# Two-layer transformer with convolution, RWKV-style recurrence and attention branches, then feed-forward

A Trainium2 kernel in raw Bass, and a series of changes to it. Each change is traced through the code, then its result is given.

The kernel runs two layers over 768 tokens held channel-major in SBUF, with context and sequence segments side by side. SP streams weight slabs into two slots, while the tensor, scalar and vector engines run each phase as hand-written programs that share eight PSUM banks and one arena of SBUF columns. In the recurrence phase, the three compute engines loop over four head pairs: each prepares its operands, walks six 128-token blocks in two directions, and then reads the result out. The class `Count` turns layer, pass and step into the semaphore value to await, `phase_barrier_in` separates the stages of a head pair, and `phase_barrier` separates the phases.

## The inputs

The reference program's inputs, by name, type and shape:

~~~text
x: float32 [1, 512, 1024]
c: float32 [1, 1024]
ctx: float32 [1, 256, 1024]
c_ctx: float32 [1024]
w_ada: float32 [2, 1024, 6144]
b_ada: float32 [2, 6144]
norm_g: float32 [2, 4, 1024]
w_in: float32 [2, 1024, 7936]
conv_w: float32 [2, 3, 512]
rwkv_mu: float32 [2, 2, 1664]
rwkv_w0: float32 [2, 2, 512]
rwkv_w2: float32 [2, 2, 64, 512]
rwkv_a0: float32 [2, 2, 512]
rwkv_a2: float32 [2, 2, 64, 512]
rwkv_kk: float32 [2, 512]
rwkv_ka: float32 [2, 512]
rwkv_rk: float32 [2, 8, 64]
rwkv_g2: float32 [2, 128, 512]
lnx_g: float32 [2, 512]
lnx_b: float32 [2, 512]
na_rpb: float32 [2, 8, 15, 31]
w_up: float32 [2, 3, 512, 1024]
w_o: float32 [2, 1024, 1024]
w_ffn_in: float32 [2, 1024, 5632]
w_ffn_out: float32 [2, 2816, 1024]
~~~

## The kernel

This version passes the check below. Parts that the changes do not touch are left out, as marked.

~~~python
import math
from contextlib import ExitStack
import numpy as np
import concourse.bass as bass
from concourse import mybir
D, SEQ, CTX, DEPTH, MIX, HD, FF = 1024, 512, 256, 2, 512, 64, 2816
P = 128
T = CTX + SEQ
GW, GR = 64, SEQ // 64
NROW, NCOL = 8, 16
KD, KM, NJ = D // P, MIX // P, FF // P
HP = MIX // P
CHUNK = 64
NBLK = T // P
SEGS = [(0, CTX), (CTX, T)]
DSEG = [[(0, CTX), (CTX, T)], [(SEQ, T), (0, SEQ)]]
QCOLS = 16
KCOLS = 32
KEY0 = [0, 8, 24, 32]
VCOL0 = [0, 16, 8, 24, 40, 32, 48]
VARIANT = [0, 1, 1, 2]
RPB = (2 * NROW - 1) * (2 * NCOL - 1)
RPB_PAD = 16
BX = 48
DECAY = math.exp(-0.5)
EPS, LN_EPS = 1e-6, 64e-5
V_NG, V_CW, V_MU, V_MUL, V_W0, V_A0 = 0, 32, 44, 68, 70, 78
V_KK, V_KA, V_RK, V_LG, V_LB, V_BA = 86, 90, 94, 98, 102, 106
NV = V_BA + 48
def constants():
# ... lines 31 to 46 left out
    resets = [np.broadcast_to(tok % CHUNK != 0, (P, T)), np.broadcast_to(tok % CHUNK != CHUNK - 1, (P, T))]
    rwkv = np.concatenate(gram + [lows, ups] + resets, 1).astype(np.float32)
    tt = np.arange(SEQ)
    freq = 10000.0 ** (-np.arange(16, dtype=np.float32) / 16)
# ... lines 51 to 60 left out
    attn = np.concatenate([np.cos(ang), np.sin(ang) * sign] + neg, 1).astype(np.float32)
    return glob, rwkv, attn
class Count:
    def __init__(self, sem, passes=1, per=1, primed=0):
        self.sem, self.passes, self.per, self.primed = sem, passes, per, primed
        self.total = primed + passes * per
    def ready(self, use, i, k=1):
        return i * self.per + (use * self.total + self.primed + k)
    def free(self, use, i, k=1):
        return i * self.per + (use * self.total + k)
def program(nc, a, debug=None):
    F = mybir.dt.float32
    ALU = mybir.AluOpType
    ACT = mybir.ActivationFunctionType
    AX = mybir.AxisListType.X
    ctx = ExitStack()
    with ctx:
        def sb(name, n):
            return ctx.enter_context(nc.sbuf_tensor(name, [P, n], F))
        def sem(name):
            return ctx.enter_context(nc.semaphore(name))
        glob = sb("glob", 4 * P)
        IDENT, MEAN_D, SAME, PERM = [glob[:, j * P:(j + 1) * P] for j in range(4)]
# ... lines 84 to 91 left out
        NA_ = 9216 + 25600
        arena = sb("arena", NA_)
        bank = [ctx.enter_context(nc.psum_tensor(f"bank{i}", [P, 512], F)) for i in range(8)]
        RES = resid[:, :].rearrange("p (k t) -> p k t", k=KD)
        HX = hx[:, :].rearrange("p (k t) -> p k t", k=KD)
        CIN = cin[:, :].rearrange("p (k s) -> p k s", s=2)
        MOD = mod[:, :].rearrange("p (j s) -> p j s", s=2)
        DER = der[:, :].rearrange("p (n k s) -> p n k s", n=4, s=2)
        class Carve:
            def __init__(self, at):
                self.at = at
            def __call__(self, n):
                self.at += n
                assert self.at <= NA_, self.at
                return arena[:, self.at - n:self.at]
        BR = arena[:, 0:3 * HP * T].rearrange("p (n k t) -> p n k t", n=3, k=HP)
        WS0 = 3 * HP * T
        norm_ws = Carve(NA_ - 5 * T)
        NSQ = [norm_ws(T), norm_ws(T)]
        NRS = norm_ws(T)
        NTMP = [norm_ws(T), norm_ws(T)]
# ... lines 113 to 119 left out
        ada_prod = Count(sem("ada_products"), 12)
        ada_copy = Count(sem("ada_copied"), 12, primed=1)
        ada_scales = sem("ada_scales")
        sq_made = Count(sem("squares_made"), 8)
        sq_used = Count(sem("squares_used"), 8)
        rs_made = sem("rms_made")
        ap_scaled = Count(sem("norm_scaled"), 4, 2)
        ap_shift = Count(sem("norm_shifted"), 4, 2, primed=2)
        segs_of = lambda l, all_tokens=False: [0, 1] if (l == 0 or all_tokens) else [1]
        nbar = {}
        PHASES = 10
        TOTAL_BARRIERS = PHASES * DEPTH
        def phase_barrier(e, name):
            nbar[name] = nbar.get(name, 0) + 1
            e.drain().then_inc(phase_end, 1)
            e.wait_ge(phase_end, 4 * nbar[name])
        LOADS = []
# ... lines 137 to 150 left out
        def wait_slab(pe, l, name, i, s):
            pe.wait_ge(slab_full[s], i * 16 + (first_pass[l, name] + 1) * 16)
        def block(n_in_slab, idx):
            s, j = divmod(idx, n_in_slab)
            return slots[s][:, j * P:(j + 1) * P]
        def products(outs, blocks, rhs, segs):
            for s in segs:
                for k, w in enumerate(blocks):
                    last = nc.tensor.matmul(outs[s], w, rhs(k, s), start=(k == 0), stop=(k == len(blocks) - 1))
            return last
        def hx_rhs(k, s):
            return HX[:, k, SEGS[s][0]:SEGS[s][1]]
        def pair(i, width=(CTX, SEQ)):
            return [bank[i][:, 0:width[0]], bank[i + 1][:, 0:width[1]]]
        def sync_program(sp):
            for l in range(DEPTH):
                for name, passes, cols in LOADS:
                    with sp.Fori(0, passes) as i:
                        for s in range(2):
                            sp.wait_ge(slab_used, i * 2 + (2 * first_pass[l, name] + s + 1))
                            sp.dma_start(slots[s][:, 0:cols], a[name][l, bass.ds(i * 2 + s, 1), :, :].rearrange("a p n -> p (a n)"))\
                              .then_inc(slab_full[s], 16)
# ... lines 173 to 185 left out
        def ada_dve(dve, l):
            dve.wait_ge(s_wload, 16 * (l + 1))
            dve.sem_inc(ada_copy.sem, 1)
            with dve.Fori(0, 12) as i:
                dve.wait_ge(ada_prod.sem, ada_prod.ready(l, i))
# ... lines 191 to 193 left out
            dve.drain()
            for n, (part, is_scale) in enumerate([(1, True), (2, False), (4, True), (5, False)]):
                g = vec[:, V_NG + n * KD:V_NG + (n + 1) * KD].unsqueeze(2).to_broadcast([P, KD, 2])
                nc.vector.scalar_tensor_tensor(out=DER[:, n], in0=MOD[:, part * KD:(part + 1) * KD, :], scalar=1.0 if is_scale else 0.0,
# ... lines 198 to 210 left out
        def stats_pe(pe, use, segs):
            for k in range(KD):
                pe.wait_ge(sq_made.sem, sq_made.ready(use, k))
                for s in segs:
                    last = nc.tensor.matmul(pair(0)[s], MEAN_D, NSQ[k % 2][:, SEGS[s][0]:SEGS[s][1]], start=(k == 0), stop=(k == KD - 1))
                last.then_inc(sq_used.sem, 1)
        def norm_dve(dve, use, half, segs):
            lo = SEGS[segs[0]][0]
            dve.wait_ge(rs_made, 2 * use + 1)
            with dve.Fori(0, KD // 2) as i:
                for b in range(2):
                    dve.wait_ge(ap_shift.sem, ap_shift.free(use, i, b + 1))
                    nc.vector.tensor_tensor(NTMP[b][:, lo:T], RES[:, bass.ds(i * 2 + b, 1), lo:T].rearrange("p a t -> p (a t)"), NRS[:, lo:T], ALU.mult)\
                      .then_inc(ap_scaled.sem, 1)
        def norm_act(act, use, half, segs):
            act.sem_inc(ap_shift.sem, 2)
            with act.Fori(0, KD // 2) as i:
                for b in range(2):
# ... lines 229 to 246 left out
        conv_prod = Count(sem("conv_products"), HP, 3)
        cg_copied = Count(sem("conv_c_gate_copied"), HP, 1, primed=1)
        z_made = Count(sem("conv_z_made"), HP, 1, primed=1)
        conv_made = Count(sem("conv_made"), HP, 1, primed=1)
        cw = Carve(WS0)
        ZP = cw(T + 3)
        CG, CA = cw(T), cw(T)
        ZSEG = [(1, 1 + CTX), (2 + CTX, 2 + T)]
# ... lines 255 to 264 left out
        def conv_act(act, l):
            act.sem_inc(cg_copied.sem, 1)
            with act.Fori(0, HP) as i:
                act.wait_ge(conv_prod.sem, conv_prod.ready(l, i, 2))
                act.wait_ge(z_made.sem, z_made.free(l, i))
                for s in segs_of(l):
                    last = nc.scalar.activation(CG[:, SEGS[s][0]:SEGS[s][1]], pair(2)[s], ACT.Copy)
                last.then_inc(cg_copied.sem, 1)
        def conv_dve(dve, l):
            nc.vector.memset(ZP, 0.0)
            dve.drain()
            dve.sem_inc(z_made.sem, 1)
            dve.sem_inc(conv_made.sem, 1)
            with dve.Fori(0, HP) as i:
                dve.wait_ge(cg_copied.sem, cg_copied.ready(l, i))
# ... lines 280 to 298 left out
                last.then_inc(conv_made.sem, 1)
        rw = Carve(2 * HP * T)
        RC = rw(2 * 256 + 2 * 6 * P + 2 * T)
        GMASK = [RC[:, 0:256], RC[:, 256:512]]
        LOWER = [RC[:, 512 + j * P:512 + (j + 1) * P] for j in range(6)]
        UPPER = [RC[:, 512 + (6 + j) * P:512 + (7 + j) * P] for j in range(6)]
        KEEP = [RC[:, 512 + 12 * P:512 + 12 * P + T], RC[:, 512 + 12 * P + T:512 + 12 * P + 2 * T]]
        RW_N = 512 + 12 * P + 2 * T
        ZL = rw(T + 3)
        LD = rw(2 * T).rearrange("p (d t) -> p d t", d=2)
        SG, GT, BONUS = rw(T), rw(T), rw(T)
        DD = [rw(NBLK * 5 * P).rearrange("p (b o t) -> p b o t", b=NBLK, o=5) for _ in range(2)]
        YD = rw(2 * T).rearrange("p (d t) -> p d t", d=2)
        DC = rw(2 * 2 * NBLK).rearrange("p (d c) -> p d c", d=2)
        ARZ = [rw(512).rearrange("p (h o t) -> p h o t", h=2, o=2) for _ in range(2)]
        BKC = [rw(512).rearrange("p (c o t) -> p c o t", c=2, o=2) for _ in range(2)]
        alias = rw.at
        ZR = [rw(T + 3) for _ in range(3)]
        TMP = [rw(T) for _ in range(8)]
        end_a = rw.at
        rw.at = alias
        STG = [rw(640).rearrange("p (o t) -> p o t", o=5) for _ in range(2)]
        VT = [rw(P) for _ in range(2)]
        NAK = [[rw(512).rearrange("p (h o t) -> p h o t", h=2, o=2) for _ in range(2)] for _ in range(2)]
        XX = [rw(512).rearrange("p (x h t) -> p x h t", x=2, h=2) for _ in range(2)]
        T1 = [rw(256).rearrange("p (h t) -> p h t", h=2) for _ in range(2)]
        WR = [rw(256).rearrange("p (h o j) -> p h o j", h=2, o=2) for _ in range(2)]
        ZQ = [rw(256).rearrange("p (o h j) -> p o h j", o=2, h=2) for _ in range(2)]
        GS = [rw(P) for _ in range(2)]
        MH = [rw(256).rearrange("p (c t) -> p c t", c=2) for _ in range(2)]
        HDD = [rw(256).rearrange("p (c t) -> p c t", c=2) for _ in range(2)]
        ST = [rw(P) for _ in range(2)]
        DCS = [rw(2) for _ in range(2)]
        rw_tables = sem("rwkv_tables_loaded")
        lora_prod = sem("lora_products")
        lora_copy = sem("lora_copied")
        lora_mix = sem("lora_mixed")
        lora_act = sem("lora_activated")
        hp_prod = Count(sem("head_products"), HP, 4)
        hp_copy = Count(sem("head_copied"), HP, 2)
        pre_prod = Count(sem("prep_products"), HP, 2 * 3)
        pre_act = Count(sem("prep_activations"), HP, 2 * 4)
        pre_dve = Count(sem("prep_vector"), HP, 2 * 4)
        NPE, NDV, NAC = 16, 15, 5
        blk_pe = [Count(sem(f"block_products_{n}"), HP * NBLK, NPE) for n in ("fwd", "bwd")]
        blk_dve = [Count(sem(f"block_vector_{n}"), HP * NBLK, NDV, primed=1) for n in ("fwd", "bwd")]
        blk_act = [Count(sem(f"block_copies_{n}"), HP * NBLK, NAC) for n in ("fwd", "bwd")]
        post_dve = Count(sem("readout_vector"), HP, 2)
        post_pe = Count(sem("readout_products"), HP, 2)
        post_act = Count(sem("readout_activations"), HP, 2)
        def lora_pe(pe, l):
            for t in range(2):
                wait_slab(pe, l, "w_lora", 0, t)
                products(pair(2 * t), [slots[t][:, k * P:(k + 1) * P] for k in range(KD)], hx_rhs, [0, 1]).then_inc(lora_prod, 1)
            nc.tensor.drain().then_inc(slab_used, 2)
        def lora_act_(act, l):
            act.wait_ge(lora_mix, 3 * l + 1)
            act.wait_ge(lora_prod, 2 * l + 1)
            for s in range(2):
                nc.scalar.activation(ZL[:, ZSEG[s][0]:ZSEG[s][1]], pair(0)[s], ACT.Copy)
            act.drain().then_inc(lora_copy, 1)
            act.wait_ge(lora_prod, 2 * l + 2)
            for s in range(2):
                nc.scalar.activation(SG[:, SEGS[s][0]:SEGS[s][1]], pair(2)[s], ACT.Sigmoid)
            for d in range(2):
                act.wait_ge(lora_mix, 3 * l + 2 + d)
                last = nc.scalar.activation(LD[0:64, d, :], LD[0:64, d, :], ACT.Tanh)
            last.then_inc(lora_act, 1)
        def mix_ops(dve, Z, mu, d, out):
            off = -1 if d == 0 else 1
            for s in range(2):
                (z0, z1), (o0, o1) = ZSEG[s], DSEG[d][s]
                nc.vector.tensor_tensor(out[:, o0:o1], Z[:, z0 + off:z1 + off], Z[:, z0:z1], ALU.subtract)
            dve.drain()
            for s in range(2):
                (z0, z1), (o0, o1) = ZSEG[s], DSEG[d][s]
                last = nc.vector.scalar_tensor_tensor(out=out[:, o0:o1], in0=out[:, o0:o1], scalar=mu, in1=Z[:, z0:z1], op0=ALU.mult, op1=ALU.add)
            return last
        def lora_dve(dve, l):
            for z in [ZL] + ARZ_FLAT:
                nc.vector.memset(z, 0.0)
            dve.drain().then_inc(lora_mix, 1)
            dve.wait_ge(lora_copy, l + 1)
            for d in range(2):
                mix_ops(dve, ZL, vec[:, V_MUL + d:V_MUL + d + 1], d, LD[:, d, :]).then_inc(lora_mix, 1)
            nc.vector.tensor_scalar(OMKA, vec[:, V_KA:V_KA + HP], -1.0, 1.0, ALU.mult, ALU.add)
        ARZ_FLAT = [x.rearrange("p h o t -> p (h o t)") for x in ARZ + BKC]
        omka = sb("omka", HP)
        OMKA = omka[:, :]
        def blocked(x):
            return x.rearrange("p (b t) -> p b t", b=NBLK)
        def heads_pe(pe, l, hp):
            wait_slab(pe, l, "w_heads", hp, 0)
            for t in range(3):
                if t == 1:
                    wait_slab(pe, l, "w_heads", hp, 1)
                products(pair(2 * t), [block(14, t * KD + k) for k in range(KD)], hx_rhs, [0, 1]).then_inc(hp_prod.sem, 1)
            products(pair(6), [block(14, 26)], lambda k, s: SG[:, SEGS[s][0]:SEGS[s][1]], [0, 1]).then_inc(hp_prod.sem, 1)
            pe.wait_ge(hp_copy.sem, hp_copy.ready(l, hp, 1))
            for d in range(2):
                if d == 1:
                    pe.wait_ge(pre_act.sem, pre_act.ready(l, hp, 2 + 1))
                w = block(14, 24 + d)
                for rows, b in ((slice(0, 64), 0), (slice(64, 128), 2)):
                    for s in range(2):
                        o0, o1 = DSEG[d][s]
                        last = nc.tensor.matmul(pair(b)[s], w[rows], LD[rows, d, o0:o1], start=True, stop=True)
                last.then_inc(pre_prod.sem, 1)
                pe.wait_ge(pre_act.sem, pre_act.ready(l, hp, 4 * d + 2))
                for s in range(2):
                    o0, o1 = DSEG[d][s]
                    last = nc.tensor.matmul(pair(4)[s], SAME, TMP[6][:, o0:o1], start=True, stop=True)
                last.then_inc(pre_prod.sem, 1)
                pe.wait_ge(pre_dve.sem, pre_dve.ready(l, hp, 4 * d + 3))
                pe.wait_ge(hp_copy.sem, hp_copy.ready(l, hp, 2))
                for s in range(2):
                    o0, o1 = DSEG[d][s]
                    last = nc.tensor.matmul(pair(6)[s], SAME, TMP[6][:, o0:o1], start=True, stop=True)
                last.then_inc(pre_prod.sem, 1)
            nc.tensor.drain().then_inc(slab_used, 2)
        def heads_act(act, l, hp):
            act.wait_ge(zr_clear.sem, zr_clear.ready(l, hp))
            for t in range(3):
                act.wait_ge(hp_prod.sem, hp_prod.ready(l, hp, t + 1))
                for s in range(2):
                    nc.scalar.activation(ZR[t][:, ZSEG[s][0]:ZSEG[s][1]], pair(2 * t)[s], ACT.Copy)
            act.drain().then_inc(hp_copy.sem, 1)
            act.wait_ge(hp_prod.sem, hp_prod.ready(l, hp, 4))
            for s in range(2):
                nc.scalar.activation(GT[:, SEGS[s][0]:SEGS[s][1]], pair(6)[s], ACT.Copy)
            act.drain().then_inc(hp_copy.sem, 1)
# ... lines 430 to 453 left out
        def heads_dve(dve, l, hp):
            mu = lambda d, o: vec[:, bass.ds(hp + (V_MU + (d * 3 + o) * HP), 1)]
            for z in ZR:
                nc.vector.memset(z, 0.0)
            dve.drain().then_inc(zr_clear.sem, 1)
            dve.wait_ge(hp_copy.sem, hp_copy.ready(l, hp, 1))
            for d in range(2):
                if d == 1:
                    dve.wait_ge(pre_act.sem, pre_act.ready(l, hp, 4))
                for o in range(3):
                    mix_ops(dve, ZR[o], mu(d, o), d, TMP[o])
                dve.drain()
                nc.vector.tensor_scalar(TMP[7], TMP[1], vec[:, bass.ds(hp + V_KK, 1)], None, ALU.mult).then_inc(pre_dve.sem, 1)
                nc.vector.tensor_copy(DD[d][:, :, 4, :], blocked(TMP[2]))
                dve.wait_ge(pre_act.sem, pre_act.ready(l, hp, 4 * d + 1))
                sl = slice(None) if d == 0 else slice(None, None, -1)
                nc.vector.tensor_tensor_scan(TMP[4][:, sl], KEEP[d][:, sl], TMP[3][:, sl], 0.0, ALU.mult, ALU.add)
                dve.drain()
                nc.vector.tensor_tensor(E3, TMP[4], TMP[3], ALU.subtract)
                dve.wait_ge(pre_prod.sem, pre_prod.ready(l, hp, 3 * d + 2))
                for s in range(2):
                    o0, o1 = DSEG[d][s]
                    nc.vector.tensor_scalar(TMP[6][:, o0:o1], pair(4)[s], 1e-24, None, ALU.max)
                dve.drain().then_inc(pre_dve.sem, 1)
                nc.vector.tensor_scalar(TMP[3], TMP[5], vec[:, bass.ds(hp + V_KA, 1)], omka[:, bass.ds(hp, 1)], ALU.mult, ALU.add)
                dve.drain()
                nc.vector.tensor_tensor(TMP[1], TMP[1], TMP[3], ALU.mult)
                dve.wait_ge(pre_act.sem, pre_act.ready(l, hp, 4 * d + 3))
                nc.vector.tensor_tensor(TMP[7], TMP[7], TMP[6], ALU.mult)
                dve.drain()
                nc.vector.scalar_tensor_tensor(out=TMP[6], in0=TMP[0], scalar=vec[:, bass.ds(hp + V_RK, 1)], in1=TMP[1], op0=ALU.mult, op1=ALU.mult)\
                  .then_inc(pre_dve.sem, 1)
                nc.vector.tensor_tensor(DD[d][:, :, 3, :], blocked(TMP[1]), blocked(E2), ALU.mult)
                nc.vector.tensor_tensor(DD[d][:, :, 1, :], blocked(TMP[0]), blocked(TMP[4]), ALU.mult)
                nc.vector.scalar_tensor_tensor(out=DD[d][:, :, 0, :], in0=blocked(TMP[7]), scalar=-1.0, in1=blocked(E3), op0=ALU.mult, op1=ALU.mult)
                nc.vector.tensor_tensor(TMP[5], TMP[7], TMP[5], ALU.mult)
                dve.drain()
                nc.vector.tensor_tensor(DD[d][:, :, 2, :], blocked(TMP[5]), blocked(E2), ALU.mult)
                dve.wait_ge(pre_prod.sem, pre_prod.ready(l, hp, 3 * d + 3))
                for s in range(2):
                    (o0, o1), (c0, c1) = DSEG[d][s], SEGS[s]
                    dst = BONUS[:, c0:c1] if d == 0 else TMP[6][:, c0:c1]
                    nc.vector.tensor_tensor(dst, pair(6)[s], TMP[2][:, o0:o1], ALU.mult)
                dve.drain()
                if d == 1:
                    nc.vector.tensor_tensor(BONUS, BONUS, TMP[6], ALU.add)
                dve.drain().then_inc(pre_dve.sem, 1)
            for d in range(2):
                nc.vector.memset(ST[d], 0.0)
        def at_block(d, n):
            return n if d == 0 else (NBLK - 1) - n
        def block_pe(pe, l, it):
            b = lambda d, j: bank[4 * d + j]
            n = [0]
            def step(d, last, k):
                last.then_inc(blk_pe[d].sem, 1)
            def on_dve(d, k):
                pe.wait_ge(blk_dve[d].sem, blk_dve[d].ready(l, it, k))
            def on_act(d, k):
                pe.wait_ge(blk_act[d].sem, blk_act[d].ready(l, it, k))
            for d in range(2):
# ... lines 515 to 518 left out
                rhs = ARZ[d].rearrange("p h o t -> p (h o t)")
                nc.tensor.matmul(b(d, 1)[:, :], STG[d][:, 2, :], rhs, start=True, stop=True)
                step(d, nc.tensor.matmul(b(d, 2)[:, :], STG[d][:, 3, :], rhs, start=True, stop=True), 1)
            for d in range(2):
                on_dve(d, 1)
                on_act(d, 2)
                for h in range(2):
                    nc.tensor.matmul(b(d, 3)[:, h * P:(h + 1) * P], NAK[d][0][:, h, 0, :], IDENT, start=True, stop=True)
                    last = nc.tensor.matmul(b(d, 0)[:, h * P:(h + 1) * P], NAK[d][1][:, h, 0, :], VT[d], start=True, stop=True)
                step(d, last, 2)
            for m in range(1, 6):
                for d in range(2):
                    on_dve(d, 2 * m)
                    for h in range(2):
                        last = nc.tensor.matmul(b(d, 1)[:, h * P:(h + 1) * P], NAK[d][0][:, h, 0, :], XX[d][:, 0, h, :], start=True, stop=True)
                    step(d, last, 2 * m + 1)
                for d in range(2):
                    on_dve(d, 2 * m + 1)
                    for h in range(2):
                        if m < 5:
                            nc.tensor.matmul(b(d, 2)[:, h * P:(h + 1) * P], XX[d][:, 1, h, :], T1[d][:, h, :], start=True, stop=True)
                        last = nc.tensor.matmul(b(d, 2)[:, (2 + h) * P:(3 + h) * P], T1[d][:, h, :], XX[d][:, 1, h, :], start=True, stop=True)
                    step(d, last, 2 * m + 2)
            for d in range(2):
                on_dve(d, 12)
                on_act(d, 3)
                for h in range(2):
                    last = nc.tensor.matmul(b(d, 3)[:, h * P:(h + 1) * P], XX[d][:, 1, h, :], WR[d][:, h].rearrange("p o j -> p (o j)"), start=True, stop=True)
                step(d, last, 13)
            for d in range(2):
                on_act(d, 4)
                for h in range(2):
                    rows = slice(h * HD, (h + 1) * HD)
                    nc.tensor.matmul(b(d, 0)[rows, 0:P], ZQ[d][:, 0, h, :], NAK[d][0][:, h, 1, :], start=True, stop=True)
                    nc.tensor.matmul(b(d, 1)[rows, 0:P], ZQ[d][:, 1, h, :], NAK[d][0][:, h, 1, :], start=True, stop=False, skip_group_check=True)
                    nc.tensor.matmul(b(d, 1)[rows, 0:P], VT[d][:, rows], NAK[d][1][:, h, 1, :], start=False, stop=False, skip_group_check=True)
                z = ZQ[d][:, 0].rearrange("p h j -> p (h j)")
                q = ZQ[d][:, 1].rearrange("p h j -> p (h j)")
                for c in range(2):
                    nc.tensor.matmul(b(d, 2)[:, c * P:(c + 1) * P], z, BKC[d][:, c, 0, :], start=True, stop=True)
                for c in range(2):
                    nc.tensor.matmul(b(d, 3)[:, c * P:(c + 1) * P], BKC[d][:, c, 0, :], q, start=True, stop=False)
                    last = nc.tensor.matmul(b(d, 3)[:, c * P:(c + 1) * P], BKC[d][:, c, 1, :], VT[d], start=False, stop=True)
                step(d, last, 14)
            for j in range(2):
                for d in range(2):
                    c = j if d == 0 else 1 - j
                    cols = slice(c * CHUNK, (c + 1) * CHUNK)
                    on_dve(d, 13 + j)
                    nc.tensor.matmul(b(d, 1)[:, cols], ST[d], GS[d][:, cols], start=False, stop=(j == 1), skip_group_check=True)
                    step(d, nc.tensor.matmul(b(d, 2)[:, j * P:(j + 1) * P], MH[d][:, c, :], ST[d], start=True, stop=True), 15 + j)
        def block_act(act, l, it, n):
            b = lambda d, j: bank[4 * d + j]
            for d in range(2):
                blk = at_block(d, n)
                act.wait_ge(blk_dve[d].sem, blk_dve[d].ready(l, it, 0))
                nc.scalar.activation(DCS[d], DC[:, d, bass.ds(blk * 2, 2)], ACT.Copy)
                nc.scalar.activation(STG[d].rearrange("p o t -> p (o t)"), DD[d][:, bass.ds(blk, 1)].rearrange("p a o t -> p (a o t)"), ACT.Copy)
# ... lines 577 to 601 left out
        def block_dve(dve, l, it):
            b = lambda d, j: bank[4 * d + j]
            def bc(x, n):
                return x.unsqueeze(1).to_broadcast([P, n] + list(x.shape[1:]))
            def on_pe(d, k):
                dve.wait_ge(blk_pe[d].sem, blk_pe[d].ready(l, it, k))
            for d in range(2):
                on_pe(d, 1)
                for j in range(2):
                    last = nc.vector.tensor_tensor(NAK[d][j].rearrange("p h o t -> p h (o t)"), b(d, 1 + j)[:, :].rearrange("p (h t) -> p h t", h=2), bc(GMASK[d], 2), ALU.mult)
                last.then_inc(blk_dve[d].sem, 1)
            for d in range(2):
                on_pe(d, 2)
# ... lines 615 to 618 left out
                xx = XX[d].rearrange("p x h t -> p (x h) t")
                nc.vector.tensor_tensor(xx, xx, bc(IDENT, 4), ALU.add).then_inc(blk_dve[d].sem, 1)
            for m in range(1, 6):
                for d in range(2):
                    on_pe(d, 2 * m + 1)
                    low = LOWER if d == 0 else UPPER
                    nc.vector.tensor_tensor(T1[d], b(d, 1)[:, 0:256].rearrange("p (h t) -> p h t", h=2), bc(low[m], 2), ALU.mult).then_inc(blk_dve[d].sem, 1)
                for d in range(2):
                    on_pe(d, 2 * m + 2)
                    if m < 5:
                        x, ps = XX[d].rearrange("p x h t -> p (x h t)"), b(d, 2)[:, :]
                    else:
                        x, ps = XX[d][:, 1].rearrange("p h t -> p (h t)"), b(d, 2)[:, 256:512]
                    nc.vector.tensor_tensor(x, x, ps, ALU.add).then_inc(blk_dve[d].sem, 1)
            for d in range(2):
                on_pe(d, 14)
# ... lines 635 to 638 left out
                dve.drain()
                nc.vector.tensor_tensor(MH[d], MH[d], bc(IDENT, 2), ALU.add).then_inc(blk_dve[d].sem, 1)
            for j in range(2):
                for d in range(2):
                    c = j if d == 0 else 1 - j
                    on_pe(d, 15 + j)
                    nc.vector.scalar_tensor_tensor(out=ST[d], in0=b(d, 2)[:, j * P:(j + 1) * P], scalar=DCS[d][:, c:c + 1], in1=HDD[d][:, c, :], op0=ALU.mult, op1=ALU.add)\
                      .then_inc(blk_dve[d].sem, 1)
        def readout_pe(pe, l, hp):
            for j, src in enumerate((TMP[0], TMP[2])):
                pe.wait_ge(*( (post_dve.sem, post_dve.ready(l, hp, 1)) if j == 0 else (post_act.sem, post_act.ready(l, hp, 1)) ))
                for s in range(2):
                    last = nc.tensor.matmul(pair(2 * j)[s], SAME, src[:, SEGS[s][0]:SEGS[s][1]], start=True, stop=True)
                last.then_inc(post_pe.sem, 1)
        def readout_act(act, l, hp):
# ... lines 654 to 660 left out
        def readout_dve(dve, l, hp, it_last):
            for d in range(2):
                dve.wait_ge(blk_act[d].sem, blk_act[d].ready(l, it_last, NAC))
            for s in range(2):
                (c0, c1), (o0, o1) = SEGS[s], DSEG[1][s]
                nc.vector.tensor_tensor(TMP[0][:, c0:c1], YD[:, 0, c0:c1], YD[:, 1, o0:o1], ALU.add)
            dve.drain().then_inc(post_dve.sem, 1)
            dve.wait_ge(post_pe.sem, post_pe.ready(l, hp, 1))
            for s in range(2):
                c0, c1 = SEGS[s]
                nc.vector.scalar_tensor_tensor(out=TMP[1][:, c0:c1], in0=pair(0)[s], scalar=-1.0 / HD, in1=TMP[0][:, c0:c1], op0=ALU.mult, op1=ALU.add)
            dve.drain().then_inc(post_dve.sem, 1)
            dve.wait_ge(post_act.sem, post_act.ready(l, hp, 2))
            nc.vector.tensor_tensor(TMP[1], TMP[1], TMP[3], ALU.mult)
            dve.drain()
            nc.vector.tensor_scalar(TMP[1], TMP[1], vec[:, bass.ds(hp + V_LG, 1)], vec[:, bass.ds(hp + V_LB, 1)], ALU.mult, ALU.add)
            dve.drain()
            nc.vector.tensor_tensor(TMP[1], TMP[1], BONUS, ALU.add)
            dve.drain()
            nc.vector.tensor_tensor(BR[:, 1, bass.ds(hp, 1), :].rearrange("p a t -> p (a t)"), TMP[1], GT, ALU.mult)
            dve.drain()
        def rwkv_pe(pe, l):
            lora_pe(pe, l)
            pe.wait_ge(lora_act, l + 1)
            pe.wait_ge(rw_tables, 16 * (l + 1))
            with pe.Fori(0, HP) as hp:
                heads_pe(pe, l, hp)
                phase_barrier_in(pe, l, hp, 0)
                with pe.Fori(0, NBLK) as n:
                    block_pe(pe, l, hp * NBLK + n)
                phase_barrier_in(pe, l, hp, 1)
                readout_pe(pe, l, hp)
                phase_barrier_in(pe, l, hp, 2)
        def rwkv_act(act, l):
            lora_act_(act, l)
            with act.Fori(0, HP) as hp:
                heads_act(act, l, hp)
                phase_barrier_in(act, l, hp, 0)
                with act.Fori(0, NBLK) as n:
                    block_act(act, l, hp * NBLK + n, n)
                phase_barrier_in(act, l, hp, 1)
                readout_act(act, l, hp)
                phase_barrier_in(act, l, hp, 2)
        def rwkv_dve(dve, l):
            lora_dve(dve, l)
            for d in range(2):
                dve.sem_inc(blk_dve[d].sem, 1)
            dve.wait_ge(rw_tables, 16 * (l + 1))
            with dve.Fori(0, HP) as hp:
                heads_dve(dve, l, hp)
                phase_barrier_in(dve, l, hp, 0)
                with dve.Fori(0, NBLK) as n:
                    block_dve(dve, l, hp * NBLK + n)
                phase_barrier_in(dve, l, hp, 1)
                readout_dve(dve, l, hp, hp * NBLK + (NBLK - 1))
                phase_barrier_in(dve, l, hp, 2)
        head_stage = Count(sem("engines_at_head_stage"), HP, 9)
        stages_entered = sem("head_stages_entered")
        def phase_barrier_in(e, l, hp, j):
            e.drain().then_inc(head_stage.sem, 1)
            e.wait_ge(head_stage.sem, head_stage.ready(l, hp, 3 * (j + 1)))
            e.sem_inc(stages_entered, 1)
        at = Carve(WS0)
        AC = at(2 * SEQ + 3 * 256)
        COS, SIN = AC[:, 0:SEQ], AC[:, SEQ:2 * SEQ]
        NEG = [AC[:, 2 * SEQ + j * 256:2 * SEQ + (j + 1) * 256] for j in range(3)]
        QKV = at(12 * T).rearrange("p (j t) -> p j t", j=12)
        QZ = at(2 * 2 * SEQ).rearrange("p (e o q) -> p e o q", e=2, o=2)
        QC = at(2 * CTX).rearrange("p (e q) -> p e q", e=2)
        KR = at(SEQ)
        VS = at(T)
        VA = at(9 * P).rearrange("p (j c) -> p j c", j=9)
        RT = [at(SEQ), at(SEQ)]
        BIAS = at(2 * GR * BX).rearrange("p (e r x) -> p e r x", e=2, r=GR)
        BN = at(2 * 3 * 256).rearrange("p (e v c r) -> p e v c r", e=2, v=3, c=KCOLS)
        SX = [at(512) for _ in range(2)]
        PX = [at(512) for _ in range(2)]
        PT = [at(512) for _ in range(2)]
        SM = [at(4) for _ in range(2)]
        at_tables = sem("attention_tables_loaded")
        bias_load = sem("bias_loaded")
        att_prod = Count(sem("qkv_products"), 3, 4)
        att_copy = Count(sem("qkv_copied"), 3, 4, primed=4)
        a_clear = sem("attention_cleared")
        a_bias = Count(sem("bias_masked"), HP, 1)
        a_biased = Count(sem("bias_used"), HP, 1, primed=1)
        a_stage = Count(sem("attention_staged"), HP, 1)
        a_swap = Count(sem("attention_swapped"), HP, 3)
        a_rot = Count(sem("attention_rotated"), HP, 3)
        def units(l):
            u = [(g, e, True) for g in range(4) for e in range(2)]
            if l == 0:
                u += [(g, e, False) for g in range(2) for e in range(2)]
            return u
        NU = [12, 8]
        u_score = [Count(sem(f"scores_{l}"), HP, NU[l]) for l in range(2)]
        u_prob = [Count(sem(f"probabilities_{l}"), HP, NU[l]) for l in range(2)]
        u_tr = [Count(sem(f"transposed_{l}"), HP, NU[l]) for l in range(2)]
        u_trc = [Count(sem(f"transposed_copied_{l}"), HP, NU[l]) for l in range(2)]
        u_out = [Count(sem(f"attended_{l}"), HP, NU[l]) for l in range(2)]
        u_ctx = [Count(sem(f"context_scores_copied_{l}"), HP, NU[l]) for l in range(2)]
        u_max = [Count(sem(f"maximum_{l}"), HP, NU[l]) for l in range(2)]
        u_exp = [Count(sem(f"exponentials_{l}"), HP, NU[l]) for l in range(2)]
        u_oc = [Count(sem(f"attended_copied_{l}"), HP, NU[l] // 2) for l in range(2)]
        def qkv_pe(pe, l):
            with pe.Fori(0, 3) as i:
                for t in range(4):
                    if t % 2 == 0:
                        wait_slab(pe, l, "w_att", i, t // 2)
                    pe.wait_ge(att_copy.sem, att_copy.free(l, i, t + 1))
                    products(pair(2 * t), [block(16, t * KD + k) for k in range(KD)], hx_rhs, [0, 1]).then_inc(att_prod.sem, 1)
                nc.tensor.drain().then_inc(slab_used, 2)
        def qkv_act(act, l):
            act.sem_inc(att_copy.sem, 4)
            with act.Fori(0, 3) as i:
                for t in range(4):
                    act.wait_ge(att_prod.sem, att_prod.ready(l, i, t + 1))
                    for s in range(2):
                        last = nc.scalar.activation(QKV[:, bass.ds(i * 4 + t, 1), SEGS[s][0]:SEGS[s][1]].rearrange("p a t -> p (a t)"), pair(2 * t)[s], ACT.Copy)
                    last.then_inc(att_copy.sem, 1)
        def col_major(x, reverse=False):
            if reverse:
                x = x[:, ::-1]
            return x.rearrange("p (c r) -> p r c", r=GR)
        def tokens(x):
            return x.rearrange("p (r c) -> p r c", r=GR)
        def q_of(j0, hp, s=1):
            return QKV[:, bass.ds(hp + j0 * HP, 1), SEGS[s][0]:SEGS[s][1]].rearrange("p a t -> p (a t)")
        SB = [4, 5, 6, 7]
        def attn_pe(pe, l):
            pe.wait_ge(at_tables, 16 * (l + 1))
            with pe.Fori(0, HP) as hp:
                pe.wait_ge(a_biased.sem, a_biased.free(l, hp))
                for j in range(2):
                    nc.tensor.matmul(bank[j][:, :], PERM, q_of(j, hp), start=True, stop=True).then_inc(a_swap.sem, 1)
                pe.wait_ge(a_stage.sem, a_stage.ready(l, hp))
                for j in range(9):
# ... lines 798 to 802 left out
                def scores(u):
# ... lines 804 to 807 left out
                    if lat:
                        k0 = KEY0[3 - g] * GR
                        nc.tensor.matmul(sc[:, 0:256], QZ[:, e, 0, g * P:(g + 1) * P], KR[:, k0:k0 + 256], start=True, stop=True)
                        last = nc.tensor.matmul(sc[:, 256:512], QZ[:, e, 1, g * P:(g + 1) * P], q_of(1, hp, 0), start=True, stop=True)
                    else:
                        last = nc.tensor.matmul(sc[:, 256:512], QC[:, e, g * P:(g + 1) * P], q_of(1, hp, 0), start=True, stop=True)
                    last.then_inc(u_score[l].sem, 1)
                scores(0)
# ... lines 816 to 838 left out
        def attn_act(act, l):
            act.wait_ge(a_clear, l + 1)
            with act.Fori(0, HP) as hp:
                nc.scalar.activation(VS[:, 0:CTX], q_of(2, hp, 0), ACT.Copy)
                nc.scalar.activation(col_major(VS[:, CTX:T]), tokens(q_of(2, hp)), ACT.Copy)
                for e in range(2):
                    rows = slice(e * HD, (e + 1) * HD)
                    nc.scalar.activation(col_major(QZ[rows, e, 1, :], True), tokens(q_of(0, hp)[rows]), ACT.Copy)
                    if l == 0:
                        nc.scalar.activation(QC[rows, e, :], q_of(0, hp, 0)[rows], ACT.Copy)
# ... lines 849 to 870 left out
        def attn_dve(dve, l):
# ... lines 872 to 874 left out
            dve.wait_ge(at_tables, 16 * (l + 1))
            dve.sem_inc(a_biased.sem, 1)
            with dve.Fori(0, HP) as hp:
                for j in range(2):
# ... lines 879 to 882 left out
                    if j == 0:
                        for e in range(2):
                            rows = slice(e * HD, (e + 1) * HD)
                            nc.vector.tensor_tensor(col_major(QZ[rows, e, 0, :], True), tokens(RT[0][rows]), tokens(RT[1][rows]), ALU.add)
                    else:
                        nc.vector.tensor_tensor(col_major(KR), tokens(RT[0]), tokens(RT[1]), ALU.add)
# ... lines 889 to 950 left out
        def bias_window(ap):
            rows = ap[0:31 * (2 * GR - 1) + 17]
            return bass.AP(tensor=rows.tensor, offset=rows.offset, ap=[[31, GR], [31, GR], [1, BX]])
        mg = Carve(WS0)
        MG = mg(KD * T).rearrange("p (k t) -> p k t", k=KD)
        GATE = [mg(T), mg(T)]
        MT = mg(T)
        m_prod = Count(sem("merge_products"), KD, 3)
        m_gate = Count(sem("merge_gates"), KD, 3)
        m_used = Count(sem("merge_used"), KD, 3, primed=3)
        def merge_pe(pe, l):
            segs = segs_of(l)
# ... lines 963 to 989 left out
        def merge_dve(dve, l):
            dve.sem_inc(m_used.sem, 3)
            with dve.Fori(0, KD) as i:
                for n in range(3):
# ... lines 994 to 1005 left out
        Y = arena[:, 0:KD * T].rearrange("p (k t) -> p k t", k=KD)
        o_prod = Count(sem("out_products"), 2, 4)
        o_copy = Count(sem("out_copied"), 2, 4, primed=4)
        def out_pe(pe, l):
            with pe.Fori(0, 2) as i:
# ... lines 1011 to 1017 left out
        def out_act(act, l):
            act.sem_inc(o_copy.sem, 4)
            with act.Fori(0, 2) as i:
                for t in range(4):
# ... lines 1022 to 1025 left out
        MID = arena[:, KD * T:KD * T + NJ * T].rearrange("p (j t) -> p j t", j=NJ)
        SL = [NSQ[0], NSQ[1]]
# ... lines 1028 to 1075 left out
        def _(sp):
            sync_program(sp)
            sp.wait_ge(phase_end, 4 * TOTAL_BARRIERS)
            sp.dma_start(a["out"].rearrange("p (k t) -> p k t", k=KD), RES[:, :, CTX:T]).then_inc(s_out, 16)
            sp.wait_ge(s_out, 16)
# ... lines 1081 to 1156 left out
def arrays():
    return {
        "glob": (P, 4 * P), "rwkv_tables": (P, 512 + 12 * P + 2 * T), "attn_tables": (P, 2 * SEQ + 768),
        "x": (P, KD * T), "cin": (P, KD * 2), "vec": (DEPTH, P, NV), "rpb": (DEPTH, 2 * RPB_PAD + 8 * RPB),
        "w_ada": (DEPTH, 24, P, 16 * P), "w_conv": (DEPTH, 8, P, 12 * P), "w_lora": (DEPTH, 2, P, 8 * P),
        "w_heads": (DEPTH, 8, P, 14 * P), "w_att": (DEPTH, 6, P, 16 * P), "w_merge": (DEPTH, 16, P, 18 * P),
        "w_out": (DEPTH, 4, P, 16 * P), "w_ffn_in": (DEPTH, 22, P, 16 * P), "w_ffn_out": (DEPTH, 16, P, 11 * P),
    }
# ... lines 1165 to 1167 left out
    def chan(v):
        v = np.asarray(v)
        return np.moveaxis(v.reshape(v.shape[:-1] + (-1, P)), -1, 0).reshape(P, -1)
# ... lines 1171 to 1183 left out
        def blocks(w):
            k, n = w.shape
            return w.reshape(k // P, P, n // P, P).transpose(2, 0, 1, 3)
        def slabs(name, bl):
            n, cols = arrays()[name][1], arrays()[name][3] // P
            bl = np.asarray(bl).reshape(n, cols, P, P)
            streams[name].append(bl.transpose(0, 2, 1, 3).reshape(n, P, cols * P))
# ... lines 1191 to 1217 left out
def build(nc):
    F = mybir.dt.float32
    a = {}
    for name, shape in arrays().items():
        a[name] = nc.dram_tensor("in_" + name, list(shape), F, kind="ExternalInput").ap()
    a["out"] = nc.dram_tensor("out", [P, KD * SEQ], F, kind="ExternalOutput").ap()
    return a
# ... lines 1225 to 1234 left out
~~~

## The check

Each version is built for the chip and then run in the instruction-level simulator with its race detector on. The run must end, and the outputs must be finite and agree with the reference within bounds. A version can fail by a data race (a PSUM bank conflict among them), a semaphore race, a deadlock, NaN or inf, wrong values, a read of memory that it has not written, or a refusal by the build. The simulator fills memory that was never written with NaN and refuses most reads of bytes that still belong to an earlier tile.

## Change 1, to the kernel above

This one passes the check and is taken as given; a later change starts from it.

~~~diff
--- before.py
+++ after.py
@@ -329,6 +329,7 @@
         HDD = [rw(256).rearrange("p (c t) -> p c t", c=2) for _ in range(2)]
         ST = [rw(P) for _ in range(2)]
         DCS = [rw(2) for _ in range(2)]
+        print("rwkv arena", end_a, rw.at, NA_)
         rw_tables = sem("rwkv_tables_loaded")
         lora_prod = sem("lora_products")
         lora_copy = sem("lora_copied")
@@ -341,7 +342,7 @@
         pre_dve = Count(sem("prep_vector"), HP, 2 * 4)
         NPE, NDV, NAC = 16, 15, 5
         blk_pe = [Count(sem(f"block_products_{n}"), HP * NBLK, NPE) for n in ("fwd", "bwd")]
-        blk_dve = [Count(sem(f"block_vector_{n}"), HP * NBLK, NDV, primed=1) for n in ("fwd", "bwd")]
+        blk_dve = [Count(sem(f"block_vector_{n}"), HP * NBLK, NDV) for n in ("fwd", "bwd")]
         blk_act = [Count(sem(f"block_copies_{n}"), HP * NBLK, NAC) for n in ("fwd", "bwd")]
         post_dve = Count(sem("readout_vector"), HP, 2)
         post_pe = Count(sem("readout_products"), HP, 2)
@@ -393,6 +394,8 @@
                 if t == 1:
                     wait_slab(pe, l, "w_heads", hp, 1)
                 products(pair(2 * t), [block(14, t * KD + k) for k in range(KD)], hx_rhs, [0, 1]).then_inc(hp_prod.sem, 1)
+            if True:
+                pe.wait_ge(lora_act, l + 1)
             products(pair(6), [block(14, 26)], lambda k, s: SG[:, SEGS[s][0]:SEGS[s][1]], [0, 1]).then_inc(hp_prod.sem, 1)
             pe.wait_ge(hp_copy.sem, hp_copy.ready(l, hp, 1))
             for d in range(2):
@@ -703,8 +706,6 @@
                 phase_barrier_in(act, l, hp, 2)
         def rwkv_dve(dve, l):
             lora_dve(dve, l)
-            for d in range(2):
-                dve.sem_inc(blk_dve[d].sem, 1)
             dve.wait_ge(rw_tables, 16 * (l + 1))
             with dve.Fori(0, HP) as hp:
                 heads_dve(dve, l, hp)
@@ -715,11 +716,9 @@
                 readout_dve(dve, l, hp, hp * NBLK + (NBLK - 1))
                 phase_barrier_in(dve, l, hp, 2)
         head_stage = Count(sem("engines_at_head_stage"), HP, 9)
-        stages_entered = sem("head_stages_entered")
         def phase_barrier_in(e, l, hp, j):
             e.drain().then_inc(head_stage.sem, 1)
             e.wait_ge(head_stage.sem, head_stage.ready(l, hp, 3 * (j + 1)))
-            e.sem_inc(stages_entered, 1)
         at = Carve(WS0)
         AC = at(2 * SEQ + 3 * 256)
         COS, SIN = AC[:, 0:SEQ], AC[:, SEQ:2 * SEQ]
@@ -737,6 +736,7 @@
         PX = [at(512) for _ in range(2)]
         PT = [at(512) for _ in range(2)]
         SM = [at(4) for _ in range(2)]
+        print("attention arena", at.at, NA_)
         at_tables = sem("attention_tables_loaded")
         bias_load = sem("bias_loaded")
         att_prod = Count(sem("qkv_products"), 3, 4)
~~~

## Change 2, to the kernel above

~~~diff
--- before.py
+++ after.py
@@ -341,7 +341,7 @@
         pre_dve = Count(sem("prep_vector"), HP, 2 * 4)
         NPE, NDV, NAC = 16, 15, 5
         blk_pe = [Count(sem(f"block_products_{n}"), HP * NBLK, NPE) for n in ("fwd", "bwd")]
-        blk_dve = [Count(sem(f"block_vector_{n}"), HP * NBLK, NDV, primed=1) for n in ("fwd", "bwd")]
+        blk_dve = [Count(sem(f"block_vector_{n}"), HP * NBLK, NDV) for n in ("fwd", "bwd")]
         blk_act = [Count(sem(f"block_copies_{n}"), HP * NBLK, NAC) for n in ("fwd", "bwd")]
         post_dve = Count(sem("readout_vector"), HP, 2)
         post_pe = Count(sem("readout_products"), HP, 2)
@@ -703,8 +703,6 @@
                 phase_barrier_in(act, l, hp, 2)
         def rwkv_dve(dve, l):
             lora_dve(dve, l)
-            for d in range(2):
-                dve.sem_inc(blk_dve[d].sem, 1)
             dve.wait_ge(rw_tables, 16 * (l + 1))
             with dve.Fori(0, HP) as hp:
                 heads_dve(dve, l, hp)
@@ -719,7 +717,6 @@
         def phase_barrier_in(e, l, hp, j):
             e.drain().then_inc(head_stage.sem, 1)
             e.wait_ge(head_stage.sem, head_stage.ready(l, hp, 3 * (j + 1)))
-            e.sem_inc(stages_entered, 1)
         at = Carve(WS0)
         AC = at(2 * SEQ + 3 * 256)
         COS, SIN = AC[:, 0:SEQ], AC[:, SEQ:2 * SEQ]
~~~

The change makes `blk_dve` unprimed, removes the matching `sem_inc` in `rwkv_dve`, and stops `phase_barrier_in` from incrementing `stages_entered`. Two things are to be checked: whether no engine's wait depends on the count in `stages_entered`, and whether `block_act` overwrites `STG` and `DCS` only after `block_dve` has finished the preceding block, in both layers.

`phase_barrier_in` awaits `head_stage.sem` at `hp` * 9 + `l` * 36 + 3 * (j + 1), a count fed by `e.drain().then_inc(head_stage.sem, 1)` on three engines. The deleted `e.sem_inc(stages_entered, 1)` stood after that wait and on a different semaphore, which no printed line awaits. The meeting of the engines is therefore made by `head_stage` alone and keeps its arithmetic.

`blk_dve[d]` now has `total` 24 * 15 = 360, and `block_act` awaits `it` * 15 + `l` * 360 before it writes `DCS[d]` and `STG[d]`. `block_dve` adds 15 per block and direction; steps 14 and 15 are two `scalar_tensor_tensor` instructions that read `DCS[d]`. Step 15 itself follows `on_pe(d, 16)`, the last of the 16 PE steps, so the PE's matmuls on `STG[d]`, counted as step 1, have also finished.

At the first block the value is 0 and the stage barrier with j = 0 orders the copy after the head preparation. Layer 0 ends at 23 * 15 + 15 = 360, exactly what layer 1's first block awaits, so removing the increment and `primed=1` together leaves every wait on its step.

Verdict: it passes the check.

Result: the version passed the check.

## Change 3, on top of change 1

~~~diff
--- before.py
+++ after.py
@@ -394,8 +394,6 @@
                 if t == 1:
                     wait_slab(pe, l, "w_heads", hp, 1)
                 products(pair(2 * t), [block(14, t * KD + k) for k in range(KD)], hx_rhs, [0, 1]).then_inc(hp_prod.sem, 1)
-            if True:
-                pe.wait_ge(lora_act, l + 1)
             products(pair(6), [block(14, 26)], lambda k, s: SG[:, SEGS[s][0]:SEGS[s][1]], [0, 1]).then_inc(hp_prod.sem, 1)
             pe.wait_ge(hp_copy.sem, hp_copy.ready(l, hp, 1))
             for d in range(2):
~~~

The change removes the wait on `lora_act` that stands before the `SG` product inside `heads_pe`. Two things are to be checked: whether the PE's read of `SG` in that product follows the Sigmoid writes of the same layer for every `hp`, and whether the later matmuls on `LD` follow the Tanh writes that `lora_act` reports.

`SG` is written by the two Sigmoid activations in `lora_act_`, once per layer. Behind them on the same engine come the two Tanh activations, and the second carries `last.then_inc(lora_act, 1)`. The Trainium skill's page "PSUM — Partial Sum Buffer" states that the scalar engine's queue is strict FIFO and that an increment attached to an instruction fires on its completion. `rwkv_pe` awaits `pe.wait_ge(lora_act, l + 1)` before `with pe.Fori(0, HP) as hp:`, so all four trips read `SG` after this layer's Sigmoids. `SG` is carved before `alias`, outside the columns that `ZR`, `TMP` and `STG` share.

`LD` rows 0 to 63 are rewritten by the Tanh of each direction, the second of which supplies the awaited count. Rows 64 to 127 come from `mix_ops`; the second Tanh follows `lora_mix` at 3 * `l` + 3, so both directions are mixed by then.

The first head product writes `pair(0)`, which the scalar engine copied into `ZL` and drained before those Tanh instructions. The wait ahead of the loop covers both of its banks as well.

Verdict: it passes the check.

Result: the version passed the check.

## Change 4, to the kernel above

~~~diff
--- before.py
+++ after.py
@@ -703,8 +703,6 @@
                 phase_barrier_in(act, l, hp, 2)
         def rwkv_dve(dve, l):
             lora_dve(dve, l)
-            for d in range(2):
-                dve.sem_inc(blk_dve[d].sem, 1)
             dve.wait_ge(rw_tables, 16 * (l + 1))
             with dve.Fori(0, HP) as hp:
                 heads_dve(dve, l, hp)
~~~

The change deletes the loop in `rwkv_dve` that increments each `blk_dve` semaphore once per layer, and leaves the `Count` declarations as they are. Two things are to be checked: whether the value `block_act` awaits with `blk_dve[d].ready(l, it, 0)` is reached before the first block, and whether the values `block_pe` awaits match the steps `block_dve` has completed in both layers.

The declaration keeps `primed=1`, so `ready(0, 0, 0)` for `blk_dve[0]` is 0 + 0 + 1 + 0 = 1. With the loop gone, the first addition to that semaphore is the one on `NAK` in `block_dve`. `block_act` therefore stops at d = 0 with the count at 0, before its copies into `DCS[0]` and `STG[0]`.

`block_dve` opens with `on_pe(0, 1)`, which needs `blk_pe[0]` at 1. The PE adds that one on the matmul that reads `STG[d][:, 3, :]` at d = 0. The kernel being changed is free of data races, so this matmul is held until the scalar engine has signalled its `STG` copy; the vector engine cannot carry that signal, since it is waiting for the PE. The scalar engine awaits the vector engine, the vector engine awaits the PE, and the PE awaits the scalar engine, with all three counts at 0.

In layer 0 the values in `block_pe` are one too high as well: `on_dve(d, 1)` asks for 2 where `NAK` brings 1. That wait stands behind the `STG` matmuls, so the circle closes before it.

Verdict: it deadlocks.

Result: the version deadlocked.

~~~text
DeadlockException: Deadlock detected!
simulate(): machine quiescent with 9 timeline(s) still parked — deadlock:
  Core 0: ACT waits for DVE, DVE waits for PE, PE waits for ACT.
  The program has branches, so an instruction said to be still to come may never run.
  Core 0: ACT is stuck at I-7156 (FusedRegOps, just before kernel.py:575): block_vector_fwd (Sem132) is 0 and must be >= 1. DVE I-5073 (TensorTensor, kernel.py:611) would add 1, but comes 1 instruction after I-5072, where DVE is stuck; 29 more instructions would add to it.
  Core 0: DVE is stuck at I-5072 (TensorTensor, kernel.py:611): block_products_fwd (Sem130) is 0 and must be >= 1. PE I-861 (Matmult, kernel.py:521) would add 1, but comes 6 instructions after I-7098, where PE is stuck; 31 more instructions would add to it.
[cut]
~~~
